# A change to a kernel

A Trainium2 kernel in raw Bass. Each change is traced through the code before it is run; then its result is given, and at the end why.

## The inputs

From the reference program:

~~~python
D_MODEL = 1024
BATCH = 1
SEQ = 256
DEPTH = 1
CHUNK = 64
PLE_DIM = 256
RMS_EPS = 1e-6
LN_EPS = 1e-5
SGU_HEADS = 8
SGU_HEAD_DIM = 128
SGU_WIDTH = SGU_HEADS * SGU_HEAD_DIM
SGU_LEN = 128
SSM_HEADS = 16
SSM_HEAD_DIM = 64
SSM_INNER = SSM_HEADS * SSM_HEAD_DIM
SSM_GROUPS = 4
SSM_STATE = 128
SSM_CONV = 4
SSD_CHUNK = 128
SSM_CONV_DIM = SSM_INNER + 2 * SSM_GROUPS * SSM_STATE
N_EXPERTS = 32
TOP_K = 4
D_FF_EXPERT = 1024
SWIGLU_LIMIT = 7.0
SWIGLU_ALPHA = 1.702
MOE_BLOCK = 256
OFF_U = 0
OFF_V = OFF_U + SGU_WIDTH
OFF_Z = OFF_V + SGU_WIDTH
OFF_XBC = OFF_Z + SSM_INNER
OFF_DT = OFF_XBC + SSM_CONV_DIM
OFF_GA = OFF_DT + SSM_HEADS
OFF_GB = OFF_GA + D_MODEL
IN_PROJ_DIM = OFF_GB + D_MODEL
kernel_name = "hybrid_sgu_ssd_moe_streaming_block"
_drawn_inputs = setup_inputs
def setup_inputs(seed: int = 0) -> dict:
    key = jax.random.key(seed)
    ks = iter(jax.random.split(key, 40))
    def nrm(shape, scale):
        return jax.random.normal(next(ks), shape, jnp.float32) * scale
    def gain(shape):
        return 1.0 + nrm(shape, 0.05)
    L = DEPTH
    dt0 = jnp.exp(jax.random.uniform(next(ks), (L, SSM_HEADS), jnp.float32)
                  * (math.log(0.1) - math.log(0.001)) + math.log(0.001))
    dt_bias = dt0 + jnp.log(-jnp.expm1(-dt0))
    a_log = jnp.log(jax.random.uniform(next(ks), (L, SSM_HEADS), jnp.float32, 1.0, 16.0))
    return {
        "x": nrm((BATCH, SEQ, D_MODEL), 1.0),
        "p": nrm((L, BATCH, SEQ, PLE_DIM), 1.0),
        "mix_norm": gain((L, D_MODEL)),
        "w_in": nrm((L, D_MODEL, IN_PROJ_DIM), D_MODEL ** -0.5),
        "sgu_ln_g": gain((L, SGU_WIDTH)),
        "sgu_ln_b": nrm((L, SGU_WIDTH), 0.02),
        "sgu_w": nrm((L, SGU_HEADS, SGU_LEN, SGU_LEN), SGU_LEN ** -0.5),
        "sgu_b": 1.0 + nrm((L, SGU_HEADS, SGU_LEN), 0.1),
        "conv_w": nrm((L, SSM_CONV, SSM_CONV_DIM), SSM_CONV ** -0.5),
        "conv_b": nrm((L, SSM_CONV_DIM), 0.02),
        "dt_bias": dt_bias,
        "a_log": a_log,
        "d_skip": 1.0 + nrm((L, SSM_HEADS), 0.1),
        "ssm_norm": gain((L, SSM_INNER)),
        "w_branch_a": nrm((L, SGU_WIDTH, D_MODEL), SGU_WIDTH ** -0.5),
        "w_branch_b": nrm((L, SSM_INNER, D_MODEL), SSM_INNER ** -0.5),
        "w_out": nrm((L, D_MODEL, D_MODEL), D_MODEL ** -0.5),
        "ffn_norm": gain((L, D_MODEL)),
        "w_router": nrm((L, D_MODEL, N_EXPERTS), D_MODEL ** -0.5),
        "b_router": nrm((L, N_EXPERTS), 0.01),
        "w1": nrm((L, N_EXPERTS, D_MODEL, 2 * D_FF_EXPERT), D_MODEL ** -0.5),
        "b1": nrm((L, N_EXPERTS, 2 * D_FF_EXPERT), 0.01),
        "w2": nrm((L, N_EXPERTS, D_FF_EXPERT, D_MODEL), D_FF_EXPERT ** -0.5),
        "b2": nrm((L, N_EXPERTS, D_MODEL), 0.01),
        "ple_norm": gain((L, D_MODEL)),
        "w_ple_gate": nrm((L, D_MODEL, D_MODEL), D_MODEL ** -0.5),
        "w_ple_proj": nrm((L, PLE_DIM, D_MODEL), PLE_DIM ** -0.5),
        "final_norm": gain((D_MODEL,)),
    }
def setup_inputs(seed=0):
    import zlib
    import numpy as np
    out = dict(_drawn_inputs(seed))
    spreads = {}
    factors = {'sgu_ln_b': 3.396, 'b1': 8.0, 'b2': 8.0, 'ple_norm': 7.762}
    for name, (base, spread) in spreads.items():
        noise = np.random.default_rng([zlib.crc32(name.encode()), seed]).standard_normal(out[name].shape)
        drawn = base * np.exp(spread * noise) if base else spread * noise
        out[name] = __import__('jax').numpy.asarray(drawn.astype(out[name].dtype))
    for name, factor in factors.items():
        out[name] = (out[name] * factor).astype(out[name].dtype)
    return out
~~~

## The kernel

This version passes the check below. Parts that the changes do not touch are left out, as marked.

~~~python
from contextlib import ExitStack
import concourse.bass as bass
from concourse import mybir
FP32 = mybir.dt.float32
FP32R = mybir.dt.float32r
I32 = mybir.dt.int32
ALU = mybir.AluOpType
ACT = mybir.ActivationFunctionType
AX = mybir.AxisListType
P = 128
D = 1024
TOKENS = 256
TT = TOKENS // P
KT = D // P
W = 512
HALVES = D // W
CHUNK = 64
SGU_HEADS = 8
HEADS = 16
HEAD_DIM = 64
GROUPS = 4
HPG = HEADS // GROUPS
# ... lines 23 to 29 left out
F = 1024
# ... lines 31 to 48 left out
HALF = KT * TOKENS
NATURAL = ("v", "u", "z", "ga", "gb", "wa", "wb", "wo", "pg")
WEIGHTS = [("xbc", b, j) for b in range(4) for j in range(2)]
WEIGHTS += [(n, b, kh) for n in NATURAL for b in range(2) for kh in range(2)]
HALF_OF = {name: i for i, name in enumerate(WEIGHTS)}
NB = 4
FIRST_WA = HALF_OF["wa", 0, 0]
SPLIT = HALF_OF["pg", 0, 0]
def unit_order():
    two = [(a, b) for a in range(TT) for b in range(2)]
    nat = lambda n: [(n, b, t) for b in range(HALVES) for t in range(TT)]
# ... lines 60 to 73 stand in the diff
    u += nat("ga") + [("yaT", t, h) for t, h in two] + nat("gb")
    u += [("wa", 0, t) for t in range(TT)] + [("ybT", t, h) for t, h in two] + [("wa", 1, t) for t in range(TT)]
    u += nat("wb")
    u += [("pT",)] + [("pp", 0, t) for t in range(TT)]
    u += [("mT", t, h) for t, h in two] + [("pp", 1, 0)] + nat("wo")
# ... lines 79 to 82 left out
UNIT = {name: i for i, name in enumerate(UNITS)}
BANKS = 8
ROWS = {"ple": 0, "sgu_b": 8, "conv_b": 16, "conv_w": 32, "ffn": 32 + TAPS * CONV_TILES}
NROWS = ROWS["ffn"] + KT
XBC_HALVES = 8
def build(nc, x_in, p_in, mix_norm, w_in, sgu_ln_g, sgu_ln_b, sgu_w, sgu_b, conv_w, conv_b, dt_bias,
# ... lines 89 to 91 left out
    with ctx:
        def sb(name, shape, dt=FP32):
            return ctx.enter_context(nc.sbuf_tensor(name, shape, dt))
        def sem(name):
            return ctx.enter_context(nc.semaphore(name))
        def alias(name, at, shape, dt=FP32R):
            with ExitStack() as inner:
                if at:
                    inner.enter_context(nc.sbuf_tensor(f"below_{name}", [P, at // 4], FP32))
                return inner.enter_context(nc.sbuf_tensor(name, shape, dt))
        X_AT, HT_AT = 0, TT * D * 4
        BLK_AT = HT_AT + KT * TOKENS * 4
        RING_AT = BLK_AT + NB * HALF * 4
        CHUNK_BYTES = 2 * F * 4
        XBC_AT = RING_AT + RING * CHUNK_BYTES
        GB_AT = XBC_AT + CONV_TILES * TOKENS * 4 + 4 * TT * D * 4
        esel = alias("esel", XBC_AT + 3712 * 4, [P, P])
        b1_pair = alias("b1_pair", GB_AT + D * 4, [P, D])
        a_hi = alias("a_hi", X_AT, [P, KT, TOKENS])
        a_lo = alias("a_lo", HT_AT, [P, KT, TOKENS])
        b_hi = alias("b_hi", RING_AT + 6 * CHUNK_BYTES, [P, KT, TOKENS])
        b_lo = alias("b_lo", RING_AT + 7 * CHUNK_BYTES, [P, KT, TOKENS])
        blk_hi1 = alias("blk_hi1", RING_AT, [P, NB, HALF])
        blk_hi2 = alias("blk_hi2", RING_AT + 8 * CHUNK_BYTES, [P, NB, HALF])
        blk_lo = alias("blk_lo", BLK_AT, [P, NB, HALF])
# ... lines 117 to 124 stand in the diff
        wring = sb("wring", [P, RING, 2 * F])
        xbcT = sb("xbcT", [P, CONV_TILES, TOKENS])
        vz = sb("vz", [P, 2, TT * D])
        u = sb("u", [P, TT, D])
        ga = sb("ga", [P, TT, D])
        gb = sb("gb", [P, TT, D])
        ident = sb("ident", [P, P])
        upper = sb("upper", [P, P])
# ... lines 133 to 142 left out
        alog = sb("alog", [P, HEADS])
        dskip = sb("dskip", [P, HEADS])
        ssq = sb("ssq", [P, TT])
        rstd = sb("rstd", [P, TT])
        rstd1 = sb("rstd1", [P, TT])
        table_out = sb("table_out", [P, 8])
        ssq1 = sb("ssq1", [P, TT, HALVES])
        part1 = sb("part1", [P, TT])
        ssq2 = sb("ssq2", [P, TT, HALVES])
        rstd2 = sb("rstd2", [P, TT])
        ssq3 = sb("ssq3", [P, TT, 3])
# ... lines 154 to 159 stand in the diff
        dtx = sb("dtx", [P, 6, TT, HEADS])
        dt = sb("dt", [P, TT, HEADS])
        adt = sb("adt", [P, TT, HEADS])
        acs = sb("acs", [P, TT, 2, HEADS])
        edec = sb("edec", [P, TT, 2, HEADS])
        n_extra = sb("n_extra", [1, 1], I32)
        ids = sb("ids", [1, OVF], I32)
        def chunk(i, a=0, n=2 * F):
            return wring[:, i, a:a + n]
        v, z = (vz[:, i, :].rearrange("p (t n) -> p t n", t=TT) for i in range(2))
        def pair(ap):
            return ap.rearrange("p a n -> p (a n)")
        slots = [pair(wring[:, 0:2, :]), pair(wring[:, 2:4, :]), pair(wring[:, 4:6, :]), pair(vz[:, :, :]),
                 pair(wring[:, 8:10, :]), pair(blk[:, 0:2, :]), pair(wring[:, 10:12, :]), pair(blk[:, 2:4, :]),
                 pair(wring[:, 6:8, :])]
        bnat = chunk(4, 0, 512).rearrange("p (g n) -> p g n", g=GROUPS)
# ... lines 176 to 181 stand in the diff
        xdt = chunk(8).rearrange("p (c n) -> p c n", c=TT)
        xs = chunk(9).rearrange("p (c n) -> p c n", c=TT)
        ln_g, ln_b = chunk(10, 0, D), chunk(10, D, D)
        sgu_nat = chunk(11, 0, D).rearrange("p (g s) -> p g s", g=SGU_HEADS)
        sgu_wT = chunk(11, D, D).rearrange("p (g s) -> p g s", g=SGU_HEADS)
# ... lines 187 to 248 left out
        wdt_high = sem("wdt_high")
        wdt_low = sem("wdt_low")
# ... lines 251 to 266 left out
        consts = sem("consts")
# ... lines 268 to 278 left out
        sig_done = sem("sig_done")
        dt_neg = sem("dt_neg")
        dt_exp = sem("dt_exp")
        dt_one = sem("dt_one")
# ... lines 283 to 288 stand in the diff
        decay_done = sem("decay_done")
        v_var = sem("v_var")
        v_rstd = sem("v_rstd")
        v_done = sem("v_done")
# ... lines 293 to 349 left out
        def bank_of(name):
            return banks[UNIT[name] % BANKS]
        def wait_filled(eng, name):
            i = UNIT[name]
            eng.wait_ge(filled[i % BANKS], i // BANKS + 1)
        def wait_empty(eng, name):
            i = UNIT[name]
            if i >= BANKS:
                eng.wait_ge(drained[i % BANKS], i // BANKS)
        def wait_taken(eng, *names):
            for name in names:
                i = UNIT[name]
                eng.wait_ge(drained[i % BANKS], i // BANKS + 1)
        def all_of(kind):
            return [n for n in UNITS if n[0] == kind]
        def full(name):
            return filled[UNIT[name] % BANKS]
        def empty(name):
            return drained[UNIT[name] % BANKS]
        def weights_used(eng, i):
            kind, b, part = WEIGHTS[i]
            if kind == "xbc":
                wait_filled(eng, (kind, b, part))
# ... lines 373 to 386 left out
        def bcast(ap, shape):
            return ap.to_broadcast(shape)
        block = ctx.enter_context(nc.Block())
        @block.sync
        def _(sp):
            def load_half(i):
                kind, b, part = WEIGHTS[i]
# ... lines 394 to 403 left out
                sp.dma_start(dst, src).then_inc(blk_loaded[i % NB], 16)
            def load(dst, src, done):
                sp.dma_start(dst, src).then_inc(done, 16)
# ... lines 407 to 427 left out
            load(sgu_nat, sgu_w[0].rearrange("g t s -> t g s"), sguw_loaded)
            load(ln_g, vec(sgu_ln_g), ln_loaded)
            load(ln_b, vec(sgu_ln_b), ln_loaded)
# ... lines 431 to 434 left out
                r = (c - W1C) * RW2 * P
                return w2[0, e, r:r + RW2 * P, :].rearrange("(p k) n -> p (k n)", k=RW2)
            def load_chunk(g):
                sp.dma_start(slots[g % NSLOT], chunk_src(g // NCH, g % NCH)).then_inc(loaded[g % NSLOT], 16)
# ... lines 439 to 444 stand in the diff
                    load(p_nat, p_in[0, 0].rearrange("(t p) n -> p t n", p=P), p_loaded)
                if i in (FIRST_WA + 1, FIRST_WA + 3):
                    load_chunk((i - FIRST_WA) // 2)
                if i == FIRST_WA + NB + 1:
                    sp.wait_ge(y_done, TT)
                    load_chunk(2)
                if i == HALF_OF["wb", 0, 0]:
                    sp.wait_ge(yssq_done, TT)
                    load(wpp, w_ple_proj[0].rearrange("(k p) n -> p k n", p=P), wpp_loaded)
                if i == HALF_OF["wb", 1, 0]:
                    wait_filled(sp, ("ybT", 1, 1))
# ... lines 456 to 458 left out
            sp.wait_ge(merged, 4)
# ... lines 460 to 462 left out
            wait_filled(sp, ("wo", 0, 1))
            load_chunk(4)
            load_chunk(5)
            sp.wait_ge(b1_low, 2)
            load(b2_all, b2[0], b2_loaded)
            wait_filled(sp, ("wo", 1, 1))
            for g in range(6, NSLOT):
                load_chunk(g)
            for g in range(NSLOT, 2 * NCH):
                sp.wait_ge(chunk_used, g - NSLOT + 1)
                load_chunk(g)
            with sp.Fori(0, (E - 2) // GROUP) as i:
                for r in range(GROUP):
                    for c in range(NCH):
                        g = NCH * (2 + r) + c
                        slot = g % NSLOT
                        sp.wait_ge(chunk_used, NCH * GROUP * i + (g - NSLOT + 1))
                        sp.dma_start(slots[slot], chunk_src(GROUP * i + (2 + r), c)).then_inc(loaded[slot], 16)
            for b in range(HALVES):
                sp.wait_ge(chunk_used, NCH * E - NSLOT + b + 1)
# ... lines 483 to 485 left out
            sp.wait_ge(chunk_used, NCH * E - NSLOT + 5)
            load(fnorm, final_norm.partition_broadcast(P), fnorm_loaded)
            sp.wait_ge(extra_done, 1)
            n = sp.value_load(n_extra[0:1, 0:1], min_val=0, max_val=OVF - 1)
            with sp.If(n > 0):
                sp.wait_ge(ovf_dve, 5)
                with sp.Fori(0, n) as q:
                    e = sp.value_load(ids[0:1, bass.ds(q, 1)], min_val=0, max_val=E - 1)
                    for c in range(NCH):
                        sp.wait_ge(chunk_used, NCH * q + (NCH * E + max(0, c - 3)))
                        sp.dma_start(slots[OVF_SLOTS[c]], chunk_src(e, c)).then_inc(ovf_loaded[c], 16)
            for t in range(TT):
                sp.wait_ge(out_ready, t + 1)
                if t:
                    sp.wait_ge(half_ready, 1)
                sp.dma_start(out[0, t * P:(t + 1) * P, :], xn[:, t, :]).then_inc(stored, 16)
            sp.wait_ge(stored, 16 * TT)
        @block.gpsimd
        def _(pool):
# ... lines 505 to 515 left out
            nc.gpsimd.affine_select(out=upper[:], in_=upper[:], compare_op=ALU.is_ge, fill=0.0, base=0,
                                    pattern=[[1, P]], channel_multiplier=-1)
            nc.gpsimd.affine_select(out=strict[:], in_=strict[:], compare_op=ALU.is_ge, fill=0.0, base=-1,
                                    pattern=[[1, P]], channel_multiplier=-1).then_inc(consts, 1)
            def subtract(dst, raw, hi, done):
                nc.gpsimd.tensor_tensor(dst, raw, hi.bitcast(FP32), ALU.subtract).then_inc(done, 1)
            for i in range(XBC_HALVES):
                for c in range(2):
                    pool.wait_ge(blk_high, rounded(i, c))
                    subtract(column_half(blk_lo[:, i % NB, :], c), column_half(blk[:, i % NB, :], c),
# ... lines 526 to 532 stand in the diff
                if i:
                    pool.wait_ge(b1_low, i)
                part = slice(r * E, (r + 1) * E)
                subtract(b1_pair[part, :], b1_raw[part, :], b1_pair[part, :], b1_low)
        @block.tensor
        def _(pe):
            mm = nc.tensor.matmul
            def transposes(name, parts):
                wait_empty(pe, name)
                bank = bank_of(name)
                for i, part in enumerate(parts):
                    k, m = part.shape
                    last = nc.tensor.transpose(bank[0:m, i * P:i * P + k], part, ident[0:k, 0:k])
                last.then_inc(full(name), 1)
            def dense(name, lhsT, rhs):
# ... lines 548 to 551 left out
                last.then_inc(full(name), 1)
            def three(out, lhs, rhs, start, stop):
                mm(out, lhs[1], rhs[0], start=start, stop=False)
                mm(out, lhs[0], rhs[0], start=False, stop=False)
                return mm(out, lhs[0], rhs[1], start=False, stop=stop)
            def natural(kind, hi, lo, blocks=range(HALVES), between=None):
                for b in blocks:
                    for t in range(TT):
                        wait_empty(pe, (kind, b, t))
                    for kh in range(2):
                        i = HALF_OF[kind, b, kh]
                        pe.wait_ge(nat_low, i - XBC_HALVES + 1)
                        for t in range(TT):
                            for kk in range(4):
                                k = 4 * kh + kk
                                cols = slice(t * P, (t + 1) * P)
                                last = three(bank_of((kind, b, t))[:, :], (hi[:, k, cols], lo[:, k, cols]),
                                             (high(i)[:, kk * W:(kk + 1) * W], blk_lo[:, i % NB, kk * W:(kk + 1) * W]),
                                             k == 0, k == KT - 1)
                            if kh == 1:
                                last.then_inc(full((kind, b, t)), 1)
                        if kh == 0:
                            last.then_inc(row_half_used, 1)
                            if between is not None:
                                between()
            pe.wait_ge(consts, 1)
# ... lines 578 to 586 left out
            for b in range(4):
                for j in range(2):
# ... lines 589 to 591 left out
                    for c in range(2):
# ... lines 593 to 596 left out
                        for k in range(KT):
                            mm(to, col(high(i), k), a_hi[:, k, :], start=(k == 0), stop=False)
                        pe.wait_ge(xbc_low, 2 * i + c + 1)
                        for k in range(KT):
                            mm(to, col(raw_lo, k), a_hi[:, k, :], start=False, stop=False)
                        if i == 0 and c == 0:
                            wait_taken(pe, *all_of("xT"))
                        for k in range(KT):
                            last = mm(to, col(high(i), k), a_lo[:, k, :], start=False, stop=(k == KT - 1))
                    last.then_inc(full(name), 1)
                    if i == 0:
# ... lines 608 to 621 stand in the diff
            pe.wait_ge(adt_done, 1)
            wait_empty(pe, ("acs",))
            for c in range(TT):
                mm(bank_of(("acs",))[:, c * 2 * HEADS:c * 2 * HEADS + HEADS], upper[:], adt[:, c, :], start=True, stop=True)
# ... lines 626 to 631 stand in the diff
                    transposes(("xs", c, h), [xbcT[:, 4 * h + i, c * P:(c + 1) * P] for i in range(4)])
            transposes(("bn",), [xbcT[:, B0 + g, 0:P] for g in range(GROUPS)])
            natural("u", a_hi, a_lo)
            for c in range(TT):
                name = ("cb", c)
                wait_empty(pe, name)
                for g in range(GROUPS):
                    last = mm(bank_of(name)[:, g * P:(g + 1) * P], xbcT[:, B0 + g, c * P:(c + 1) * P],
                              xbcT[:, C0 + g, c * P:(c + 1) * P], start=True, stop=True)
                last.then_inc(full(name), 1)
            pe.wait_ge(v_done, TT)
            wait_taken(pe, *all_of("sguw"))
            for c in range(TT):
                for h in range(2):
                    name = ("mix", c, h)
                    wait_empty(pe, name)
# ... lines 648 to 662 stand in the diff
            pe.wait_ge(xdt_done, 3)
            wait_taken(pe, ("bn",))
            for hf in range(2):
                name = ("state", hf)
                wait_empty(pe, name)
                for i in range(2):
                    g = 2 * hf + i
                    last = mm(bank_of(name)[:, i * GDIM:(i + 1) * GDIM], bnat[:, g, :], xdte[:, g * GDIM:(g + 1) * GDIM],
                              start=True, stop=True)
                last.then_inc(full(name), 1)
            def y_diag(c, hf):
                name = ("yd", c, hf)
                pe.wait_ge(decay_done, c * GROUPS + 2 * hf + 2)
# ... lines 676 to 680 left out
                last.then_inc(full(name), 1)
            def y_off(hf):
                name = ("yo", hf)
                wait_taken(pe, ("state", hf))
# ... lines 685 to 689 left out
                last.then_inc(full(name), 1)
# ... lines 691 to 747 left out
            logits(1, 1).then_inc(full(("logit",)), 1)
# ... lines 749 to 756 left out
            mm(rank[:, 2 * E:3 * E], ones[:], mask[:, 1, :], start=False, stop=True,
               skip_group_check=True).then_inc(full(name), 1)
# ... lines 759 to 859 left out
            with pe.If(n > 0):
# ... lines 861 to 865 left out
                mm(TB[0:E, 1:2], upper[0:E, 0:E], ecnt[:, 1:2], start=True, stop=True).then_inc(ovf_mm, 1)
# ... lines 867 to 877 left out
                mm(TB[0:1, 448:448 + OVF], row_id[:], onehot[0:E, E:E + OVF], start=True, stop=True).then_inc(ovf_mm, 1)
# ... lines 879 to 897 left out
            def gate(b, t, kh, to, at=0, n=W):
                pe.wait_ge(pg_low, 2 * b + kh + 1)
                pe.wait_ge(tail_low, TT * kh + t + 1)
                for k in range(4 * kh, 4 * kh + 4):
                    cols, tokens = slice(k * W + at, k * W + at + n), slice(t * P, (t + 1) * P)
# ... lines 903 to 918 left out
        def _(act):
            fn = nc.scalar.activation
            def split(i, parts=range(2)):
                act.wait_ge(blk_loaded[i % NB], 16 * (i // NB + 1))
                if i < XBC_HALVES:
                    for c in parts:
                        fn(column_half(high(i), c), column_half(blk[:, i % NB, :], c), ACT.Copy).then_inc(blk_high, 1)
                else:
                    fn(high(i), blk[:, i % NB, :], ACT.Copy).then_inc(blk_high, 1)
            act.wait_ge(consts, 1)
# ... lines 929 to 934 left out
            fn(rstd[:], ssq[:], ACT.Sqrt, bias=eps[:], scale=1.0 / D).then_inc(root_done, 1)
            def taps(b, j):
                name = ("xbc", b, j)
                wait_filled(act, name)
                for c in range(2):
                    ct = 4 * b + 2 * j + c
                    wcol = ROWS["conv_w"] + (TAPS - 1) * CONV_TILES + ct
                    last = fn(xbcT[:, ct, :], bank_of(name)[:, c * TOKENS:(c + 1) * TOKENS], ACT.Identity,
                              bias=paramT[:, ROWS["conv_b"] + ct:ROWS["conv_b"] + ct + 1], scale=paramT[:, wcol:wcol + 1])
# ... lines 944 to 949 left out
            def high_parts(kind, dst):
                for t in range(TT):
                    for h in range(2):
                        name = (kind, t, h)
                        wait_filled(act, name)
                        fn(dst[:, 4 * h:4 * h + 4, t * P:(t + 1) * P], seg4(bank_of(name)[:, :]),
                           ACT.Copy).then_inc(act_high, 1)
            split(0, [0])
            act.wait_ge(xn_done, 2 * TT)
            high_parts("xT", a_hi)
            split(0, [1])
            split(1)
# ... lines 962 to 968 stand in the diff
                if i:
                    split(i + 3)
# ... lines 971 to 976 stand in the diff
            fn(alog[:], alog[:], ACT.Exp)
            act.wait_ge(dt_one, 1)
            fn(dtx[:, 4], dtx[:, 3], ACT.Ln).then_inc(dt_ln, 1)
            def split_ahead(kind, b):
                for kh in range(2):
                    i = HALF_OF[kind, b, kh] + NB - 1
                    if i < SPLIT:
                        split(i)
            def natural(kind, func, dst):
                for b in range(HALVES):
                    if kind in NATURAL:
                        split_ahead(kind, b)
                    for t in range(TT):
                        wait_filled(act, (kind, b, t))
                        fn(dst[:, t, b * W:(b + 1) * W], bank_of((kind, b, t))[:, :], func).then_inc(empty((kind, b, t)), 1)
            def copy(name, dst, src=None):
# ... lines 993 to 998 stand in the diff
            copy(("bn",), bnat.rearrange("p g n -> p (g n)"))
            act.wait_ge(acs_done, 1)
            fn(edec[:], acs[:], ACT.Exp).then_inc(edec_done, 1)
            act.wait_ge(v_var, 1)
            fn(rstd[:], ssq[:], ACT.Sqrt).then_inc(v_rstd, 1)
# ... lines 1004 to 1013 stand in the diff
                else:
                    split_ahead("z", b)
                for t in range(TT):
                    wait_filled(act, ("z", b, t))
# ... lines 1018 to 1021 left out
            for t in range(TT):
                act.wait_ge(y_done, t + 1)
                for g in range(GROUPS):
# ... lines 1025 to 1029 left out
            for b in range(HALVES):
                if b:
                    split_ahead("ga", b)
                for t in range(TT):
                    name = ("ga", b, t)
                    wait_filled(act, name)
                    fn(ga[:, t, b * W:(b + 1) * W], bank_of(name)[:, :], ACT.Sigmoid).then_inc(empty(name), 1)
# ... lines 1037 to 1052 left out
            fn(b1_pair[:, :], b1_raw, ACT.Copy).then_inc(b1_high, 1)
            fn(table_out[:, 0:1], ones[:, 0:1], ACT.Sqrt)
            wait_taken(act, *all_of("mT"))
            for b in range(HALVES):
                for t in range(TT):
# ... lines 1058 to 1068 left out
                    fn(xp[:, t, b * W:(b + 1) * W].rearrange("p (c k q) -> p c q k", k=RW1, q=P),
                       half.rearrange("p (c q k) -> p c q k", k=RW1, q=P), ACT.Copy).then_inc(xp_done, 1)
# ... lines 1071 to 1080 left out
            def take_y(j):
                act.wait_ge(chunk_used, NCH * j + NCH)
                fn(y_sb, YB[:, :], ACT.Copy).then_inc(y_copied, 1)
            def gate_high(b, kh):
                act.wait_ge(pg_loaded[2 * b + kh], 16)
                act.wait_ge(chunk_used, NCH * E - NSLOT + 3 + b)
                for k in range(4 * kh, 4 * kh + 4):
                    gain = paramT[:, ROWS["ple"] + k:ROWS["ple"] + k + 1]
                    fn(pg_hi[b][:, k * W:(k + 1) * W], pg[b][:, k * W:(k + 1) * W], ACT.Copy, scale=gain).then_inc(pg_high, 1)
# ... lines 1090 to 1102 left out
            for h in range(2):
                for t in range(TT):
                    act.wait_ge(tail_filled, TT * h + t + 1)
                    fn(b_hi[:, 4 * h:4 * h + 4, t * P:(t + 1) * P], seg4(banks[4 + TT * h + t][:, :]),
                       ACT.Copy).then_inc(tail_high, 1)
# ... lines 1108 to 1117 left out
            fn(rstd2[:], ssq[:], ACT.Sqrt, bias=eps[:], scale=1.0 / D).then_inc(x2_root, 1)
# ... lines 1119 to 1124 left out
            def square(t, at, n, part, i):
                act.wait_ge(x3_done, i)
                act.wait_ge(x3_sq, i - 1) if i > 1 else act.wait_ge(x2_sq, 4)
                fn(sq_junk[:, 0:n], x[:, t, at:at + n], ACT.Square, accum_out=ssq3[:, t, part:part + 1]).then_inc(x3_sq, 1)
# ... lines 1129 to 1150 left out
            fn(xn[:, 1, 0:W], sg[:, 1, 0:W], ACT.Copy, scale=rstd3[:, 1:2]).then_inc(half_ready, 1)
        @block.vector
        def _(dve):
            ts, tt, stt = nc.vector.tensor_scalar, nc.vector.tensor_tensor, nc.vector.scalar_tensor_tensor
            cp = nc.vector.tensor_copy
            steps = [0]
            def link(ins):
                steps[0] += 1
                ins.then_inc(dve_step, 1)
                dve.wait_ge(dve_step, steps[0])
# ... lines 1161 to 1169 left out
            def low_parts(kind, hi, lo, n):
                for t in range(TT):
                    for h in range(2):
                        n += 1
                        dve.wait_ge(act_high, n)
                        cols = (slice(None), slice(4 * h, 4 * h + 4), slice(t * P, (t + 1) * P))
                        name = (kind, t, h)
                        tt(lo[cols], seg4(bank_of(name)[:, :]), hi[cols].bitcast(FP32),
                           ALU.subtract).then_inc(empty(name), 1)
            def weight_low(*halves):
# ... lines 1180 to 1185 stand in the diff
            for t in range(TT):
                for h in range(HALVES):
                    cols = slice(h * W, (h + 1) * W)
                    stt(v[:, t, cols], x[:, t, cols], rstd[:, t:t + 1], banks[6 + h][:, :], ALU.mult,
                        ALU.mult).then_inc(xn_done, 1)
            low_parts("xT", a_hi, a_lo, 0)
            wait_filled(dve, ("param",))
            cp(paramT[:], bank_of(("param",))[:, 0:NROWS]).then_inc(empty(("param",)), 1)
# ... lines 1194 to 1206 left out
            def conv_silu(b, j, n):
# ... lines 1208 to 1210 left out
                both = xbcT[:, ct:ct + 2, :].rearrange("p c t -> p (c t)")
                tt(both, both, bank_of(name)[:, :], ALU.mult).then_inc(empty(name), 1)
            order = [(b, j) for b in range(4) for j in range(2)]
# ... lines 1214 to 1228 left out
            stt(neg, raw, -1.0, raw, ALU.mult, ALU.min).then_inc(dt_neg, 1)
            dve.wait_ge(dt_exp, 1)
            ts(one, e_, 1.0, None, ALU.add).then_inc(dt_one, 1)
# ... lines 1232 to 1237 left out
            link(stt(dt[:], raw, 0.0, log_, ALU.max, ALU.add))
            stt(adt[:], dt[:], -1.0, alog[:].unsqueeze(1).to_broadcast([P, TT, HEADS]), ALU.mult, ALU.mult).then_inc(adt_done, 1)
            dve.wait_ge(adt_done, 1)
            cp(dtx[:, 5], dtx[:, 0]).then_inc(empty(("dt",)), 1)
            def take_small():
                link(nc.vector.memset(sgu_wT[CHUNK:P, :, 0:CHUNK], 0.0))
                for h in range(2):
                    name = ("sguw", h)
                    wait_filled(dve, name)
                    cp(sgu_wT[0:CHUNK, 4 * h:4 * h + 4, :], seg4(bank_of(name)[0:CHUNK, :]))
                    cp(sgu_wT[CHUNK:P, 4 * h:4 * h + 4, CHUNK:P], seg4(bank_of(name)[CHUNK:P, :])[:, :, CHUNK:P]).then_inc(empty(name), 1)
# ... lines 1249 to 1254 stand in the diff
                cp(dtx[:, 5], dtx[:, 0]).then_inc(empty(name), 1)
            for b in range(HALVES):
                if b:
                    take_small()
                weight_low(*([11, 12] if b == 0 else [13]))
# ... lines 1260 to 1262 left out
            link(last)
            for t in range(TT):
                last = nc.vector.bn_aggr(vmean[:, t, :], vstat[:, t].rearrange("p a b -> p (a b)"))
            link(last)
            link(ts(ssq[:], vmean[:, :, 1], LN_EPS, None, ALU.add))
            nc.vector.reciprocal(ssq[:], ssq[:]).then_inc(v_var, 1)
            weight_low(14)
            def heads(ap):
                return ap.rearrange("p (h n) -> p h n", n=HEAD_DIM)
            def per_head(ap):
                return ap.unsqueeze(2).to_broadcast([P, ap.shape[1], HEAD_DIM])
            for c in range(TT):
                wait_taken(dve, ("xs", c, 0), ("xs", c, 1))
                tt(heads(xdt[:, c, :]), heads(xs[:, c, :]), per_head(dt[:, c, :]), ALU.mult).then_inc(xdt_done, 1)
# ... lines 1277 to 1295 stand in the diff
                wait_filled(dve, name)
                tt(cbm[:, c], seg4(bank_of(name)[:, :]), upper[:].unsqueeze(1).to_broadcast([P, GROUPS, P]),
                   ALU.mult).then_inc(empty(name), 1)
            weight_low(18)
            wait_taken(dve, *all_of("u"))
            for c in range(TT):
                for h in range(2):
                    name = ("mix", c, h)
                    wait_filled(dve, name)
                    for i in range(4):
                        g = 4 * h + i
                        r = ROWS["sgu_b"] + g
# ... lines 1308 to 1334 stand in the diff
                    weight_low(*([20] if b == 0 else [21, 22]))
                dve.wait_ge(zsig_done, i + 1)
                cols = z[:, t, b * W:(b + 1) * W]
                tt(cols, cols, bank_of(name)[:, :], ALU.mult).then_inc(empty(name), 1)
            wait_taken(dve, *all_of("z"))
            def y_take(c, hf):
                name = ("yd", c, hf)
                cols = xs[:, c, hf * W:(hf + 1) * W]
                wait_filled(dve, name)
                tt(cols, cols, bank_of(name)[:, :], ALU.add).then_inc(empty(name), 1)
                wait_taken(dve, name)
                if c:
# ... lines 1347 to 1349 left out
                    tt(heads(tmp), heads(bank_of(off)[:, :]), per_head(edec[:, 1, 0, 8 * hf:8 * hf + 8]), ALU.mult).then_inc(empty(off), 1)
                    wait_taken(dve, off)
                    link(tt(cols, cols, tmp, ALU.add))
            for c in range(TT):
                for hf in range(2):
                    y_take(c, hf)
                tt(z[:, c, :], z[:, c, :], xs[:, c, :], ALU.mult).then_inc(y_done, 1)
# ... lines 1357 to 1371 left out
            def gate_a(b):
                for t in range(TT):
                    name = ("wa", b, t)
                    cols = ga[:, t, b * W:(b + 1) * W]
                    wait_filled(dve, name)
                    tt(cols, cols, bank_of(name)[:, :], ALU.mult).then_inc(empty(name), 1)
# ... lines 1378 to 1383 left out
            for name in all_of("wb"):
# ... lines 1385 to 1387 left out
                cols = slice(b * W, (b + 1) * W)
                wait_filled(dve, name)
                tt(gb[:, t, cols], gb[:, t, cols], bank_of(name)[:, :], ALU.mult).then_inc(empty(name), 1)
                wait_taken(dve, name)
                tt(ga[:, t, cols], ga[:, t, cols], gb[:, t, cols], ALU.add).then_inc(merged, 1)
# ... lines 1393 to 1395 left out
            def residual(b, t):
                name = ("wo", b, t)
                cols = x[:, t, b * W:(b + 1) * W]
                wait_filled(dve, name)
                tt(cols, cols, bank_of(name)[:, :], ALU.add).then_inc(empty(name), 1)
            def residual_T(t, h):
                name = ("fT", t, h)
                wait_filled(dve, name)
                cp(hT[:, 4 * h:4 * h + 4, t * P:(t + 1) * P], seg4(bank_of(name)[:, :])).then_inc(empty(name), 1)
            for h in range(2):
# ... lines 1406 to 1409 left out
                if h == 0:
                    dve.wait_ge(x1_sq, TT)
                    ts(part1[:], ssq1[:, :, 0], 1.0 / D, RMS_EPS, ALU.mult, ALU.add).then_inc(x1_part, 1)
# ... lines 1413 to 1418 left out
            last.then_inc(empty(name), 1)
# ... lines 1420 to 1425 left out
            ts(ngm, top[:, :, 0], -1.0, None, ALU.mult).then_inc(neg_max, 1)
# ... lines 1427 to 1430 left out
            tt(mask, lg2[:, :, 0:E], lg[:, :, 0:E], ALU.not_equal).then_inc(mask_done, 1)
# ... lines 1432 to 1436 left out
            tt(gj[:, :, 0:E], ex, gsum.unsqueeze(2).to_broadcast([P, TT, E]), ALU.mult).then_inc(gate_done, 1)
# ... lines 1438 to 1448 left out
            def take_gathered():
                tt(xgT, YB[:, :].rearrange("p (k s) -> p k s", k=KT),
                   fgain[:, :].unsqueeze(2).to_broadcast([P, KT, SLOTS]), ALU.mult).then_inc(xg_done, 1)
            select(0)
            dve.wait_ge(gateT_filled, 1)
            cp(gateT, TB[0:E, 0:TOKENS]).then_inc(gateT_done, 1)
            cp(cnt, rank[0:1, 2 * E:3 * E]).then_inc(empty(("rank",)), 1)
# ... lines 1456 to 1466 left out
            def expert(j, last_one=False):
# ... lines 1468 to 1475 left out
                ts(g_sb, GLU[:, :], LIMIT, None, ALU.min).then_inc(g_done, 1)
                ts(lin_sb, LIN[:, :], LIMIT, -LIMIT, ALU.min, ALU.max).then_inc(loop_step, 1)
                dve.wait_ge(loop_step, 2 * j + 1)
                stt(act_sb, lin_sb, 1.0, g_sb, ALU.add, ALU.mult).then_inc(loop_step, 1)
# ... lines 1480 to 1493 left out
            def gate_low(b, kh):
                for k in range(4 * kh, 4 * kh + 4):
                    gain = paramT[:, ROWS["ple"] + k:ROWS["ple"] + k + 1]
                    dve.wait_ge(pg_high, KT * b + k + 1)
# ... lines 1498 to 1502 left out
            with dve.If(n > 0):
# ... lines 1504 to 1507 left out
                stt(ecnt[:, 1:2], ecnt[:, 0:1], 3.0 * SLOTS, ecnt[:, 1:2], ALU.is_gt, ALU.add).then_inc(ovf_dve, 1)
# ... lines 1509 to 1514 left out
                stt(onehot[0:E, E:E + OVF], slot_id[0:E, 0:OVF], ecnt[:, 2:3], ohtmp, ALU.is_lt, ALU.mult).then_inc(ovf_dve, 1)
                ts(rankT, TB[0:E, P:P + TOKENS], ecnt[:, 3:4], None, ALU.add).then_inc(ovf_dve, 1)
# ... lines 1517 to 1530 left out
            for h in range(2):
                for t in range(TT):
                    cols = x[:, t, h * W:(h + 1) * W]
                    dve.wait_ge(acc_done, TT if h else t + 1)
                    tt(cols, cols, ACC[t][h][:, :], ALU.add).then_inc(x2_done, 1)
            for h in range(2):
                for t in range(TT):
                    cols = (slice(None), slice(4 * h, 4 * h + 4), slice(t * P, (t + 1) * P))
                    dve.wait_ge(tail_high, TT * h + t + 1)
                    tt(b_lo[cols], seg4(banks[4 + TT * h + t][:, :]), b_hi[cols].bitcast(FP32),
                       ALU.subtract).then_inc(tail_low, 1)
# ... lines 1542 to 1545 left out
            tt(ssq[:], ssq2[:, :, 0], ssq2[:, :, 1], ALU.add).then_inc(x2_sum, 1)
            dve.wait_ge(x2_root, 1)
            nc.vector.reciprocal(rstd2[:], rstd2[:]).then_inc(x2_rstd, 1)
            def embedded(t, at, n, i):
                cols = (slice(None), t, slice(at, at + n))
                dve.wait_ge(tail_sig, i)
                link(tt(sg[cols], sg[cols], yproj[cols], ALU.mult))
                tt(x[cols], x[cols], sg[cols], ALU.add).then_inc(x3_done, 1)
            def finish(t, cols):
                stt(xn[:, t, cols], x[:, t, cols], rstd3[:, t:t + 1], fnorm[:, cols], ALU.mult, ALU.mult).then_inc(out_ready, 1)
# ... lines 1556 to 1559 left out
            tt(sg[:, 1, 0:W], x[:, 1, 0:W], fnorm[:, 0:W], ALU.mult).then_inc(spread_done, 1)
            dve.wait_ge(x3_sq, 2)
            ts(part3[:, 0:1], ssq3[:, 0, 0:1], 1.0 / D, RMS_EPS, ALU.mult, ALU.add).then_inc(x3_part, 1)
# ... lines 1563 to 1572 left out
            ts(part3[:, 1:2], part3[:, 1:2], 1.0 / D, RMS_EPS, ALU.mult, ALU.add).then_inc(x3_part, 1)
# ... lines 1574 to 1599 left out
~~~

## The check

Each version is built for the chip and then run in the instruction-level simulator with its race detector on. The run must end, and the outputs must be finite and agree with the reference within bounds. A version can fail by a data race, a semaphore race, a deadlock, NaN or inf, wrong values, a read of memory that it has not written, or a refusal by the build. The simulator fills memory that was never written with NaN and refuses most reads of bytes that still belong to an earlier tile.

## Change 1, to the kernel above

~~~diff
--- before.py
+++ after.py
@@ -60,14 +60,13 @@
     u = [("xT", t, h) for t, h in two]
     u += [("xbc", 0, 0), ("param",)]
     u += [("xbc", b, j) for b in range(4) for j in range(2)][1:]
-    u += [("dt",)]
+    u += [("dtT",), ("dt",)]
     u += nat("v")
     u += [("sguw", h) for h in range(2)]
-    u += [("acs",)] + [("xs", c, h) for c, h in two] + [("bn",)]
+    u += [("acs",), ("acsT",)] + [("xs", c, h) for c, h in two] + [("bn",)]
     u += nat("u")
     u += [("cb", c) for c in range(TT)]
     u += [("mix", c, h) for c, h in two]
-    u += [("seg", c, g) for c in range(TT) for g in range(GROUPS)]
     u += nat("z")
     u += [("state", h) for h in range(2)]
     u += [("yd", 0, 0), ("yd", 0, 1), ("yd", 1, 0), ("yo", 0), ("yd", 1, 1), ("yo", 1)]
@@ -117,8 +116,7 @@
         pg_hi = [alias("pg_hi0", BLK_AT, [P, KT * W]), alias("pg_hi1", RING_AT + 10 * CHUNK_BYTES, [P, KT * W])]
         pg_lo = [alias("pg_lo0", XBC_AT + CONV_TILES * TOKENS * 4, [P, KT * W]),
                  alias("pg_lo1", RING_AT + 8 * CHUNK_BYTES, [P, KT * W])]
-        wdt_hi = alias("wdt_hi", RING_AT + 4 * CHUNK_BYTES + 1792 * 4, [P, KT * HEADS])
-        wdt_lo = alias("wdt_lo", RING_AT + 4 * CHUNK_BYTES + 1920 * 4, [P, KT * HEADS])
+        wdt2 = alias("wdt2", RING_AT + 4 * CHUNK_BYTES + 1792 * 4, [P, KT, 2, HEADS])
         x = sb("x", [P, TT, D])
         hT = sb("hT", [P, KT, TOKENS])
         blk = sb("blk", [P, NB, HALF])
@@ -154,6 +152,9 @@
         part3 = sb("part3", [P, TT])
         rstd3 = sb("rstd3", [P, TT])
         eps = sb("eps", [P, 1])
+        dsel = sb("dsel", [2 * HEADS, HEADS])
+        nacs = sb("nacs", [P, TT, HEADS])
+        acs_rows = nc.dram_tensor("acs_rows", [TT, HEADS * P], FP32).ap()
         vstat = sb("vstat", [P, TT, 2, 6])
         vmean = sb("vmean", [P, TT, 2])
         yssq = sb("yssq", [P, TT, GROUPS])
@@ -176,6 +177,8 @@
         cbm = chunk(4, 512, 1024).rearrange("p (c g q) -> p c g q", c=TT, g=GROUPS)
         prow = chunk(4, 1536, P)
         wdt = chunk(4, 1664, KT * HEADS).rearrange("p (k h) -> p k h", k=KT)
+        acsT = chunk(4, 1536, TT * P)[0:HEADS, :]
+        dtT = chunk(5, 0, TOKENS)[0:2 * HEADS, :]
         state = chunk(5, 0, D)
         xdte = chunk(5, D, D)
         decay = [chunk(6 + c).rearrange("p (h q) -> p h q", h=HEADS) for c in range(TT)]
@@ -283,6 +286,10 @@
         dt_ln = sem("dt_ln")
         adt_done = sem("adt_done")
         acs_done = sem("acs_done")
+        nacs_done = sem("nacs_done")
+        dsel_set = sem("dsel_set")
+        acs_stored = sem("acs_stored")
+        acs_spread = [sem(f"acs_spread{c}") for c in range(TT)]
         edec_done = sem("edec_done")
         xdt_done = sem("xdt_done")
         dexp_done = sem("dexp_done")
@@ -439,6 +446,13 @@
             for i in range(NB, SPLIT):
                 weights_used(sp, i - NB)
                 load_half(i)
+                if i == HALF_OF["z", 0, 0]:
+                    wait_taken(sp, ("acsT",))
+                    load(acs_rows.rearrange("c (h q) -> h c q", h=HEADS), acsT.rearrange("h (c q) -> h c q", c=TT), acs_stored)
+                if i == HALF_OF["z", 0, 1]:
+                    sp.wait_ge(acs_stored, 16)
+                    for c in range(TT):
+                        load(decay[c].rearrange("p h q -> p (h q)"), acs_rows[c, :].partition_broadcast(P), acs_spread[c])
                 if i == HALF_OF["gb", 0, 0]:
                     wait_filled(sp, ("yo", 1))
                     load(ssm_gain.rearrange("p g n -> p (g n)"), vec(ssm_norm), ssm_loaded)
@@ -526,7 +540,7 @@
                              column_half(high(i), c), xbc_low)
                 if i == XBC_HALVES - 3:
                     pool.wait_ge(wdt_high, 1)
-                    subtract(wdt_lo[:], wdt.rearrange("p k h -> p (k h)"), wdt_hi[:], wdt_low)
+                    subtract(wdt2[:, :, 1, :], wdt, wdt2[:, :, 0, :], wdt_low)
             pool.wait_ge(xbc_low, 2 * XBC_HALVES)
             pool.wait_ge(b1_high, 1)
             for i, r in enumerate((1, 3)):
@@ -608,14 +622,22 @@
                         pe.wait_ge(rows_loaded, 16 * 5)
                         transposes(("param",), [prow[0:NROWS, :]])
             pe.wait_ge(wdt_low, 1)
-            wait_empty(pe, ("dt",))
-            for t in range(TT):
+            wait_empty(pe, ("dtT",))
+            for part in (a_hi, a_lo):
                 for k in range(KT):
-                    cols, heads = slice(t * P, (t + 1) * P), slice(k * HEADS, (k + 1) * HEADS)
-                    last = three(bank_of(("dt",))[:, t * HEADS:(t + 1) * HEADS], (a_hi[:, k, cols], a_lo[:, k, cols]),
-                                 (wdt_hi[:, heads], wdt_lo[:, heads]), k == 0, k == KT - 1)
-            last.then_inc(full(("dt",)), 1)
-            natural("v", a_hi, a_lo)
+                    last = mm(bank_of(("dtT",))[0:2 * HEADS, 0:TOKENS], wdt2[:, k].rearrange("p a h -> p (a h)"), part[:, k, :],
+                              start=(part is a_hi and k == 0), stop=(part is a_lo and k == KT - 1))
+            last.then_inc(full(("dtT",)), 1)
+            def time_steps():
+                pe.wait_ge(dsel_set, 1)
+                wait_taken(pe, ("dtT",))
+                wait_empty(pe, ("dt",))
+                for t in range(TT):
+                    last = mm(bank_of(("dt",))[:, t * HEADS:(t + 1) * HEADS], dtT[:, t * P:(t + 1) * P], dsel[:, :],
+                              start=True, stop=True)
+                last.then_inc(full(("dt",)), 1)
+            natural("v", a_hi, a_lo, [0], time_steps)
+            natural("v", a_hi, a_lo, [1])
             pe.wait_ge(sguw_loaded, 16)
             for h in range(2):
                 transposes(("sguw", h), [sgu_nat[:, 4 * h + i, :] for i in range(4)])
@@ -626,6 +648,10 @@
                 last = mm(bank_of(("acs",))[:, c * 2 * HEADS + HEADS:(c + 1) * 2 * HEADS], ones[:], adt[:, c, :],
                           start=True, stop=True)
             last.then_inc(full(("acs",)), 1)
+            wait_empty(pe, ("acsT",))
+            for c in range(TT):
+                last = mm(bank_of(("acsT",))[0:HEADS, c * P:(c + 1) * P], adt[:, c, :], upper[:], start=True, stop=True)
+            last.then_inc(full(("acsT",)), 1)
             wait_taken(pe, *all_of("xbc"))
             for c in range(TT):
                 for h in range(2):
@@ -648,15 +674,6 @@
                     for i in range(4):
                         g = 4 * h + i
                         last = mm(bank_of(name)[:, i * P:(i + 1) * P], sgu_wT[:, g, :], v[:, c, g * P:(g + 1) * P],
-                                  start=True, stop=True)
-                    last.then_inc(full(name), 1)
-            for c in range(TT):
-                for g in range(GROUPS):
-                    name = ("seg", c, g)
-                    wait_empty(pe, name)
-                    for r in range(HPG):
-                        h = g * HPG + r
-                        last = mm(bank_of(name)[:, r * P:(r + 1) * P], bcast(adt[:, c, h:h + 1], [P, P]), upper[:],
                                   start=True, stop=True)
                     last.then_inc(full(name), 1)
             natural("z", a_hi, a_lo)
@@ -962,7 +979,7 @@
             split(2)
             split(3)
             act.wait_ge(small_loaded, 16 * 7)
-            fn(wdt_hi[:], wdt.rearrange("p k h -> p (k h)"), ACT.Copy).then_inc(wdt_high, 1)
+            fn(wdt2[:, :, 0, :], wdt, ACT.Copy).then_inc(wdt_high, 1)
             wait_taken(act, ("param",))
             order = [(b, j) for b in range(4) for j in range(2)]
             for i, bj in enumerate(order):
@@ -971,6 +988,8 @@
                 taps(*bj)
                 if i:
                     conv_sigmoid(*order[i - 1])
+            wait_filled(act, ("dtT",))
+            fn(dtT, bank_of(("dtT",))[0:2 * HEADS, 0:TOKENS], ACT.Copy).then_inc(empty(("dtT",)), 1)
             conv_sigmoid(*order[-1])
             act.wait_ge(dt_neg, 1)
             fn(dtx[:, 2], dtx[:, 1], ACT.Exp).then_inc(dt_exp, 1)
@@ -993,6 +1012,8 @@
                 wait_filled(act, name)
                 fn(dst, bank_of(name)[:, :] if src is None else src, ACT.Copy).then_inc(empty(name), 1)
             natural("v", ACT.Gelu, v)
+            wait_filled(act, ("acsT",))
+            fn(acsT, bank_of(("acsT",))[0:HEADS, 0:TT * P], ACT.Copy).then_inc(empty(("acsT",)), 1)
             for c in range(TT):
                 for h in range(2):
                     copy(("xs", c, h), xs[:, c, h * W:(h + 1) * W])
@@ -1004,10 +1025,12 @@
             natural("u", ACT.Gelu, u)
             split(HALF_OF["z", 1, 1])
             for c in range(TT):
-                for g in range(GROUPS):
-                    wait_taken(act, ("seg", c, g))
-                    d = decay[c][:, g * HPG:(g + 1) * HPG, :]
-                    fn(d, d, ACT.Exp).then_inc(dexp_done, 1)
+                act.wait_ge(acs_spread[c], 16)
+                act.wait_ge(nacs_done, 1)
+                for h in range(HEADS):
+                    last = fn(decay[c][:, h, :], decay[c][:, h, :], ACT.Exp, bias=nacs[:, c, h:h + 1])
+                    if h % HPG == HPG - 1:
+                        last.then_inc(dexp_done, 1)
             for b in range(HALVES):
                 if b == 0:
                     split(HALF_OF["ga", 0, 0])
@@ -1180,6 +1203,8 @@
                 for i in halves:
                     dve.wait_ge(blk_high, rounded(i))
                     tt(blk_lo[:, i % NB, :], blk[:, i % NB, :], high(i).bitcast(FP32), ALU.subtract).then_inc(nat_low, 1)
+            dve.wait_ge(consts, 1)
+            tt(dsel[:, :], ident[0:2 * HEADS, 0:HEADS], ident[0:2 * HEADS, HEADS:2 * HEADS], ALU.add).then_inc(dsel_set, 1)
             dve.wait_ge(root_done, 1)
             link(nc.vector.reciprocal(rstd[:], rstd[:]))
             dve.wait_ge(gain_spread, 1)
@@ -1249,6 +1274,7 @@
                 name = ("acs",)
                 wait_filled(dve, name)
                 both = bank_of(name)[:, 0:TT * 2 * HEADS].rearrange("p (c a h) -> p c a h", c=TT, a=2)
+                ts(nacs[:], both[:, :, 0, :], -1.0, None, ALU.mult).then_inc(nacs_done, 1)
                 link(cp(acs[:, :, 0, :], both[:, :, 0, :]))
                 tt(acs[:, :, 1, :], both[:, :, 1, :], acs[:, :, 0, :], ALU.subtract).then_inc(acs_done, 1)
                 dve.wait_ge(acs_done, 1)
@@ -1277,19 +1303,14 @@
             dve.wait_ge(edec_done, 1)
             dve.wait_ge(xdt_done, TT)
             tt(heads(xdte), heads(xdt[:, 0, :]), per_head(edec[:, 0, 1, :]), ALU.mult).then_inc(xdt_done, 1)
-            for c in range(TT):
-                tt(heads(xs[:, c, :]), heads(xs[:, c, :]), per_head(dskip[:]), ALU.mult)
             weight_low(15)
             dve.wait_ge(v_rstd, 1)
             dve.wait_ge(ln_loaded, 32)
             for t in range(TT):
-                last = ts(v[:, t, :], v[:, t, :], vmean[:, t, 0:1], rstd[:, t:t + 1], ALU.subtract, ALU.mult)
+                last = stt(v[:, t, :], v[:, t, :], vmean[:, t, 0:1], ln_g, ALU.subtract, ALU.mult)
             link(last)
             for t in range(TT):
-                last = tt(v[:, t, :], v[:, t, :], ln_g, ALU.mult)
-            link(last)
-            for t in range(TT):
-                tt(v[:, t, :], v[:, t, :], ln_b, ALU.add).then_inc(v_done, 1)
+                stt(v[:, t, :], v[:, t, :], rstd[:, t:t + 1], ln_b, ALU.mult, ALU.add).then_inc(v_done, 1)
             weight_low(16, 17)
             for c in range(TT):
                 name = ("cb", c)
@@ -1308,27 +1329,15 @@
                         cols = u[:, c, g * P:(g + 1) * P]
                         last = stt(cols, bank_of(name)[:, i * P:(i + 1) * P], paramT[:, r:r + 1], cols, ALU.add, ALU.mult)
                     last.then_inc(empty(name), 1)
-            def segments(c, g):
-                name = ("seg", c, g)
-                wait_filled(dve, name)
-                for r in range(HPG):
-                    h = g * HPG + r
-                    last = ts(decay[c][:, h, :], bank_of(name)[:, r * P:(r + 1) * P], acs[:, c, 0, h:h + 1], 0.0,
-                              ALU.subtract, ALU.min)
-                last.then_inc(empty(name), 1)
-            def decays(c, g, n):
-                dve.wait_ge(dexp_done, n + 1)
-                d = decay[c][:, g * HPG:(g + 1) * HPG, :]
-                tt(d, d, cbm[:, c, g, :].unsqueeze(1).to_broadcast([P, HPG, P]), ALU.mult).then_inc(decay_done, 1)
             weight_low(19)
             wait_taken(dve, ("cb", 0), ("cb", 1))
-            order = [(c, g) for c in range(TT) for g in range(GROUPS)]
-            for i, cg in enumerate(order):
-                segments(*cg)
-                if i >= 2:
-                    decays(*order[i - 2], i - 2)
-            for i in (-2, -1):
-                decays(*order[i], len(order) + i)
+            for c in range(TT):
+                for g in range(GROUPS):
+                    dve.wait_ge(dexp_done, c * GROUPS + g + 1)
+                    d = decay[c][:, g * HPG:(g + 1) * HPG, :]
+                    stt(d, d, 1.0, cbm[:, c, g, :].unsqueeze(1).to_broadcast([P, HPG, P]), ALU.min, ALU.mult).then_inc(decay_done, 1)
+            for c in range(TT):
+                tt(heads(xs[:, c, :]), heads(xs[:, c, :]), per_head(dskip[:]), ALU.mult)
             for i, name in enumerate(all_of("z")):
                 _, b, t = name
                 if t == 0:
~~~

### Trace

1. The hunks, in order.
- Unit order: adds `("dtT",)` before dt and `("acsT",)` after acs, removes eight seg units.
- Aliases: `wdt_hi`/`wdt_lo` become `wdt2` [P,8,2,16] in chunk 4, words 1792..2047.
- New SBUF `dsel` [32,16] and `nacs` [P,2,16]; new DRAM `acs_rows` [2,2048].
- Views: `acsT` = chunk 4 words 1536..1791, 16 partitions; `dtT` = chunk 5 words 0..255, 32 partitions.
- Semaphores `nacs_done`, `dsel_set`, `acs_stored`, `acs_spread[2]`.
- SP: stores acsT at half z00, loads both decay chunks by broadcast at z01.
- Pool: the low part of wdt goes to `wdt2[:, :, 1, :]`.
- PE: dtT product, `time_steps` inside v, acsT product, seg products removed.
- ACT: wdt2 high part, dtT and acsT copies, 32 Exps with bias `nacs`.
- DVE: dsel, nacs, fused v normalisation, `min` after Exp, dskip product moved.

2. Unit numbers. xT 0-3, xbc00 4, param 5, other xbc 6-12, dtT 13 (bank 5), dt 14 (bank 6), v 15-18, sguw 19-20, acs 21 (bank 5), acsT 22 (bank 6), xs 23-26, bn 27, u 28-31, cb 32-33, mix 34-37, z 38-41, state 42-43, yd from 44. dtT waits `drained[5] >= 1`, given by DVE's param copy. dt waits `drained[6] >= 1`, xbc unit 6. acs waits `drained[5] >= 2`, given by ACT's dtT copy. acsT waits `drained[6] >= 2`, given by DVE's dt drain. u unit 30 waits `drained[6] >= 3`, given by the acsT copy. Each drain follows its own fill, so ACT and DVE increments on one semaphore stay ordered.

3. Later units move by -6, so their banks move by 2. Fixed banks such as `banks[6 + h]` in the early gain stage precede unit 6 and do not move. The late ones (`ACC`, `TB`, `YB`, `banks[4 + ...]`) depend on lines 79 to 82 and on omitted waits; that part cannot be settled from the printed lines.

4. dtT arithmetic. `wdt2[:, k]` flattens to 32 contiguous columns: 16 high, 16 low. The moving operand is 256 tokens, so the output is 32 x 256 in one bank. Start is true only at `part is a_hi and k == 0`, stop at the last a_lo. Rows 0-15 hold high weights times both activation parts, rows 16-31 the low ones. `dsel` is `ident[0:32, 0:16] + ident[0:32, 16:32]`, which is one at rows h and h+16. The second product therefore gives tokens by heads, as dt needs.

5. Who writes these first? ACT writes `wdt2[:, :, 0, :]` with `wdt_high`; Pool waits it and gives `wdt_low`; PE waits that. dsel is guarded by `consts`, then `dsel_set`. dtT is written by ACT and PE does `wait_taken(pe, ("dtT",))`. `state` later covers dtT's bytes, but its copy follows a PE fill issued after time_steps. An earlier tenant of chunk 5 would be in omitted lines 187 to 248.

6. Can `time_steps` deadlock? It runs after the first half of v block 0, so PE now needs `nat_low >= 1` (half 8) before dt is filled. The printed DVE code resumes at `weight_low(11, 12)`, so halves 8 to 10 are made in omitted lines. If half 8 were made only after the dt wait, a cycle would form. The printed lines do not show it. On ACT, `split(i + 3)` reaches split(10) before `wait_filled(act, ("dtT",))`, so ACT does not hold half 8 back. PE makes dtT after all xbc products, and the final `conv_sigmoid` comes after the dtT copy, which needs nothing from it. No cycle appears there.

7. acsT. The product is `adt[:, c, :]` transposed times `upper`: row h, column q is the sum over s <= q, the cumulative sum. The destination overwrites prow and wdt. PE read prow for param, and ACT waited param drained. Pool's read of wdt leads through `wdt_low`, PE and dtT filled to ACT. Words 1536..1791 touch neither cbm (512..1535) nor wdt2 (1792 on). This closes.

8. The DRAM trip. SP at i=16 does `wait_taken(sp, ("acsT",))`, which is `drained[6] >= 3`, then stores as h, c, q. At i=17 it waits `acs_stored` 16 before either broadcast load. The Trainium skill's DMA page says the full 16 is what shows that the data landed, and that a DMA reading another's output must be issued after that wait; both hold. Each `acs_spread[c]` has one DMA, so no shared count can be met early.

9. Decay destination. Chunks 6 and 7 are also b_hi and b_lo, used from yaT on. The loads are issued after `weights_used` of half 13, a u half, and PE starts u after `wait_taken(pe, *all_of("xbc"))`, so xbc consumers have finished. ACT's `split(19)` needs SP beyond i=17, and SP's added wait on ACT is only for the acsT copy, already passed by ACT. No cycle.

10. Exps. ACT waits `acs_spread[c]` 16 and `nacs_done`. Heads 3, 7, 11, 15 increment `dexp_done`: 1..4 for c=0, 5..8 for c=1. DVE waits `c * GROUPS + g + 1`, from 1 to 8, matching. The ScalarE page has that queue strict FIFO, so the fourth head's completion covers its group. `decay_done` still reaches 8.

11. Range. Formerly the clamp `0.0, ALU.min` stood before Exp. Now Exp sees acs_q - acs_p, positive for q < p. With A up to 16, dt0 up to 0.1 and noise through softplus, a head with dt0*A near 0.5 sums to about 0.5*1.6*128 = 100, above 88.7, so Exp probably yields +inf in some masked places. Then `stt(d, d, 1.0, cbm, ALU.min, ALU.mult)` makes it 1, times cbm's exact 0 there. No inf times zero occurs, and no output sees it. The open point is whether an intermediate inf alone is rejected; the stated demand is on outputs.

12. nacs reads the acs bank before `cp(dtx[:, 5], ...)` drains it, in FIFO order on DVE. The bias is [P,1], legal. v: `(v - mean) * ln_g`, link, then `* rstd + ln_b`, algebraically the same; `v_rstd` and `ln_loaded` are waited first, and `v_done` still reaches 2.

13. dskip product. It now follows the decays. Between it and `y_take` stand four z products, each incrementing its drain, and `wait_taken(dve, *all_of("z"))`. That wait is met only by later instructions of the same FIFO queue, so the xs write is complete. xdt read the unscaled xs earlier.

14. Removed seg. PE enters z after mix; z waits drains of units 30 to 33, all given before. state waits mix 34, 35; yd(1,0), unit 46, waits z unit 38, drained by DVE after the decays, which do not depend on yd. SBUF grows by under 200 bytes.

15. Weighing. No fault is certain. The riskiest new access is ACT's read of decay after the DRAM trip, closed by `sp.wait_ge(acs_stored, 16)` and `act.wait_ge(acs_spread[c], 16)`. What remains is the intermediate inf, first among the doubts, then the unseen place of `weight_low(8)` and the late fixed banks. The forecast is a pass with moderate confidence.

Verdict before the run: it passes the check (chance of passing: 60 in 100).

### Result

The version produced NaN or inf.

~~~text
NonfiniteError: dt.float32@wring_set+14080:[[24576, 128], [1, 128]]_acted has 216 nonfinite elements, 1.318359375%
~~~

## Trying a fix

Step 11 named it: Exp sees positive `acs_q - acs_p`. With wring rows of 24576, offset 14080 is chunk 6, word 1792, so `decay[0]` head 14; 216 of its 128 x 128 Exp results are nonfinite. A bound must precede Exp; the later `ALU.min` with 1.0 comes too late.

~~~diff
--- before.py
+++ after.py
@@ -1027,5 +1027,5 @@
             for c in range(TT):
                 act.wait_ge(acs_spread[c], 16)
-                act.wait_ge(nacs_done, 1)
+                act.wait_ge(nacs_done, c + 2)
                 for h in range(HEADS):
                     last = fn(decay[c][:, h, :], decay[c][:, h, :], ACT.Exp, bias=nacs[:, c, h:h + 1])
@@ -1319,4 +1319,7 @@
                    ALU.mult).then_inc(empty(name), 1)
             weight_low(18)
+            for c in range(TT):
+                dve.wait_ge(acs_spread[c], 16)
+                tt(decay[c], decay[c], acs[:, c, 0, :].unsqueeze(2).to_broadcast([P, HEADS, P]), ALU.min).then_inc(nacs_done, 1)
             wait_taken(dve, *all_of("u"))
             for c in range(TT):
~~~

`min(acs_q, acs_p)` plus the bias `-acs_p` is never above zero, so Exp stays finite and kept entries are unchanged. DVE raises `nacs_done` to 2 and 3, and ACT waits for those counts. SP issues both spreads before half 18, and they need nothing later from DVE or ACT, so no cycle appears. The remaining risk is a hidden fault in the shifted late units or fixed banks; a pass is more likely. Chance of passing: 77 in 100.

The patched version passed the check.

The run confirms that bounding the argument before Exp removes the nonfinite values, and the late banks raised nothing; the patched version was not run on a chip. The patch cures the fault and keeps the DRAM trip. It gives up some freedom: each chunk's Exps now wait for a DVE op placed behind `weight_low(18)`. ACT's own `acs_spread` wait is left redundant, and the later `ALU.min` with 1.0 is needless apart from rounding of Exp at zero.

## Why change 1 failed

The check lists "NaN or inf" without limiting it to outputs, and the run shows that a nonfinite intermediate fails too. Before the change, `ALU.subtract, ALU.min` with 0.0 in `segments` bounded every exponent, masked ones included, before Exp.

On a chip the arithmetic of the code gives min(inf, 1.0) = 1, times the exact zero that `upper` leaves in `cbm`, so only the checker objects. That was not run.

The trace in hindsight. Step 11 worked out the overflow, left its rejection as an open point and leaned on "the stated demand is on outputs". That overlooked the unqualified "NaN or inf" in the check, and ACT writes the inf to SBUF before any `ALU.min` sees it. The guard in the removed `segments` showed what had been moved behind the Exp. Step 15 repeated the error by listing the inf only as a doubt.

Step 10 names the wrong page: that ScalarE's queue is strict FIFO is stated on the Trainium skill's TensorE and PSUM pages. Its conclusion about the fourth head holds.

To carry over. When a clamp is moved from before an Exp to after it, bound the Exp's argument over every element written, masked ones included, and count an inf in an intermediate as a failure where the check does not limit "NaN or inf" to the outputs.
